# A change to a kernel

A Trainium2 kernel in Tile. Each change is traced through the code before it is run; then its result is given, and at the end why.

## The inputs

From the reference program:

~~~python
D_MODEL = 1024
BATCH = 1
SEQ = 512
DEPTH = 2
GRID_W = 64
CTX_LEN = 256
N_MIXERS = 4
QBLOCK = 128
ROPE_BASE = 10000.0
LN_EPS = 1e-5
RMS_EPS = 1e-6
NEG_INF = -1e30
DEEPNORM_ALPHA = (2.0 * DEPTH) ** 0.25
DEEPNORM_BETA = (8.0 * DEPTH) ** -0.25
MLA_HEADS = 16
MLA_NOPE_DIM = 64
MLA_ROPE_DIM = 32
MLA_V_DIM = 64
MLA_Q_LORA = 384
MLA_KV_LORA = 256
NA_HEADS = 16
NA_HEAD_DIM = 64
NA_ROWS = 8
NA_COLS = 16
NA_QCOLS = 16
NA_KCOLS = 32
DIFF_HEADS = 8
DIFF_HEAD_DIM = 64
SWA_HEADS = 16
SWA_KV_HEADS = 4
SWA_HEAD_DIM = 64
SWA_WINDOW = 128
FFN_HIDDEN = 2816
FFN_CONV = 3
kernel_name = 'hybrid_diffusion_prefix_trunk'
~~~

The reference program's inputs, by name, type and shape:

~~~text
x: float32 [1, 512, 1024]
c: float32 [1, 1024]
ctx: float32 [1, 256, 1024]
c_ctx: float32 [1024]
ada_w: float32 [2, 1024, 6144]
ada_b: float32 [2, 6144]
ln1_g: float32 [2, 1024]
ln1_b: float32 [2, 1024]
ln2_g: float32 [2, 1024]
ln2_b: float32 [2, 1024]
ffn_w_in: float32 [2, 1024, 5632]
ffn_conv_w: float32 [2, 3, 5632]
ffn_conv_b: float32 [2, 5632]
ffn_w_out: float32 [2, 2816, 1024]
mla_w_in: float32 [1, 1024, 672]
mla_q_norm: float32 [1, 384]
mla_kv_norm: float32 [1, 256]
mla_w_qb: float32 [1, 384, 1536]
mla_w_kvb: float32 [1, 256, 2048]
mla_w_o: float32 [1, 1024, 1024]
na_w_qkv: float32 [1, 1024, 3072]
na_rpb: float32 [1, 16, 15, 31]
na_w_o: float32 [1, 1024, 1024]
diff_w_qkv: float32 [0, 1024, 3072]
diff_lambda: float32 [0, 4, 64]
diff_subln: float32 [0, 128]
diff_w_o: float32 [0, 1024, 1024]
swa_w_qkv: float32 [0, 1024, 1536]
swa_sinks: float32 [0, 16]
swa_w_o: float32 [0, 1024, 1024]
~~~

## The kernel

This version passes the check below. Parts that the changes do not touch are left out, as marked.

~~~python
from contextlib import ExitStack
import concourse.bass as bass
import concourse.tile as tile
from concourse import mybir
from concourse.masks import make_identity
from concourse._compat import with_exitstack
F32 = mybir.dt.float32
F32R = mybir.dt.float32r
AF = mybir.ActivationFunctionType
ALU = mybir.AluOpType
AX = mybir.AxisListType
PSUM = bass.MemoryType.PSUM
DRAM = bass.MemoryType.DRAM
D = 1024
S = 512
C = 256
T = S + C
NH = 16
KD = D // 128
FC = 22
ALPHA = 4.0 ** 0.25
LN_EPS = 1e-5
RMS_EPS = 1e-6
MLA_SCALE = 96.0 ** -0.5
NA_SCALE = 64.0 ** -0.5
GEOM = (0, 1, 1, 2)
BAND = (0, 64, 192, 256)
NVK = ((0, 1), (6, 7), (7, 8), (2, 3))
RPB = 15 * 31
PAD = 32
def f(ap):
    return ap.bitcast(F32)
def chunks(ap, k):
    return ap.rearrange("p (k n) -> p k n", k=k)
@with_exitstack
def trunk(ctx, tc, x, cx, cc, ada_w, ada_b, vec, ln1_g, ln1_b, ln2_g, ln2_b, w_in, w_out, m_in, m_qb,
# ... lines 37 to 39 left out
    def pool(name, bufs=1, side=None, space=None):
        kw = {}
        if side:
            kw["side"] = side
        if space is not None:
            kw["space"] = space
        es = ExitStack()
        p = es.enter_context(tc.tile_pool(name=name, bufs=bufs, **kw))
        return p, es.close
# ... lines 49 to 58 left out
    def bank2(name):
        return pp.tile([128, 2, 512], F32, name=name, tag="sc", bufs=2)
    def bank(name, shape, tag="pj"):
        return pp.tile(shape, F32, name=name, tag=tag, bufs=2)
    vt = const.tile([128, vec.shape[1]], F32, name="vt")
    cct = const.tile([128, KD, 2], F32, name="cct")
    nc.sync.dma_start(cct, cc)
    nc.sync.dma_start(vt, vec)
    ident = const.tile([128, 128], F32, name="ident")
    make_identity(nc, ident)
    sil = const.tile([128, KD, 32], F32, name="sil")
    nc.vector.memset(sil, 0.0)
    nc.scalar.activation(sil[:, :, 0:2], cct, AF.Silu)
    mhalf = const.tile([128, 1], F32, name="mhalf")
    nc.vector.memset(mhalf, -0.5)
    fmp = const.tile([128, 2, 3, 2, 16], F32, name="fmp")
    comb = const.tile([128, 3, 2, 2, 8], F32, name="comb")
    QN, KN, LNV, CW, CB = 0, 3, 5, 5 + 64, 5 + 64 + 264
    def lnv(layer, which):
        return vt[:, LNV + (layer * 4 + which) * 8:LNV + (layer * 4 + which) * 8 + 8]
    gates = dram.tile([2, 2, 2, D], F32, name="gates")
    resid = dram.tile([3, T, D], F32, name="resid")
    rp = dram.tile([NH * RPB + 2 * PAD], F32, name="rp")
    zrow = const.tile([1, PAD], F32, name="zrow")
    nc.vector.memset(zrow, 0.0)
    def load(src, n=2048):
        raw = rawp.tile([128, 2048], F32, name="raw", tag="raw", bufs=2)
        last_load[0] = nc.sync.dma_start(raw[:, :n], src).ins
        return raw
    last_load = [None]
    def unit(src, n=2048, p=None, tag="w", bufs=3, eng="p", size=None):
        raw = load(src, n)
        p = p or stream
        hi = p.tile([128, size or 2048], F32R, name=tag + "h", tag=tag + "h", bufs=bufs)
        lo = p.tile([128, size or 2048], F32R, name=tag + "l", tag=tag + "l", bufs=bufs)
        for a in range(0, n, 1024):
            b = min(a + 1024, n)
            nc.scalar.copy(hi[:, a:b], raw[:, a:b])
        for i, a in enumerate(range(0, n, 512)):
            b = min(a + 512, n)
            e = nc.gpsimd if eng == "p" or (eng == "m" and i % 3 == 0) else nc.vector
            e.tensor_tensor(lo[:, a:b], raw[:, a:b], f(hi[:, a:b]), op=ALU.subtract)
        return hi, lo
    def mm3(ps, ah, al, bh, bl, start, stop):
        nc.tensor.matmul(ps, ah, bh, start=start, stop=False)
        nc.tensor.matmul(ps, ah, bl, start=False, stop=False)
        nc.tensor.matmul(ps, al, bh, start=False, stop=stop)
    ada_sb = {}
    def ada_begin(layer, g):
        sb = adap.tile([128, 512], F32, name="adasb", tag="adasb", bufs=1)
        src = bass.AP(tensor=ada_b.tensor, offset=ada_b.offset + (layer * 3 + g) * 2048,
                      ap=[[512, 4], [0, 32], [1, 512]])
        nc.sync.dma_start(sb, src)
        ada_sb[layer, g] = sb
    def ada_rows(layer, g, k0, k1):
        sb = ada_sb[layer, g]
        ps = bank("adaps", [128, 512])
        for k in range(k0, k1):
            raw = load(ada_w[layer, g, k])
            for j in range(4):
                nc.tensor.matmul(ps[32 * j:32 * j + 32, :], sil[:, k, :], raw[:, 512 * j:512 * j + 512],
                                 start=(k == k0), stop=(k == k1 - 1), tile_position=(0, 32 * j),
                                 skip_group_check=True)
        nc.vector.tensor_tensor(sb, ps, sb, op=ALU.add)
# ... lines 123 to 135 left out
    def ada_pieces():
        for layer, g in ((0, 1), (0, 2), (1, 0), (1, 1), (1, 2)):
            for k in range(0, KD, 2):
                def piece(layer=layer, g=g, k=k):
                    if k == 0:
                        ada_begin(layer, g)
                    ada_rows(layer, g, k, k + 2)
                yield piece
            yield lambda layer=layer, g=g: ada_end(layer, g)
    def combine(slot, layer, which, sc, sh):
        for s in range(2):
            a1 = small.tile([128, 8], F32, name="a1", tag="a1")
            nc.vector.tensor_scalar(a1, sc[:, s], 1.0, None, op0=ALU.add)
            nc.vector.tensor_tensor(comb[:, slot, s, 0], lnv(layer, which), a1, op=ALU.mult)
            nc.vector.tensor_tensor(a1, lnv(layer, which + 1), a1, op=ALU.mult)
            nc.vector.tensor_tensor(comb[:, slot, s, 1], a1, sh[:, s], op=ALU.add)
    def bcast(p, src, tag):
        t = p.tile([128, D], F32, name="bc_" + tag, tag=tag, bufs=1)
        nc.sync.dma_start(t, src.to_broadcast([128, D]))
        return t
    opool, close_o = pool("o0", side="left")
    o = opool.tile([128, 8, T], F32, name="o")
    cpool, close_c = pool("c0", side="right")
    cqh = cpool.tile([128, 3, T], F32R, name="cqh")
    cql = cpool.tile([128, 3, T], F32R, name="cql")
    ckh = cpool.tile([128, 2, T], F32R, name="ckh")
    ckl = cpool.tile([128, 2, T], F32R, name="ckl")
    kph = cpool.tile([128, T], F32R, name="kph")
    kpl = cpool.tile([128, T], F32R, name="kpl")
# ... lines 165 to 169 left out
    kct = p0.tile([128, 4, 2, 16], F32, name="kct")
# ... lines 171 to 173 left out
    def load_x(t):
        xt = p0.tile([128, D], F32, name="xt", tag="xt", bufs=2)
        nc.sync.dma_start(xt, x[t * 128:t * 128 + 128] if t < 4 else cx[(t - 4) * 128:(t - 4) * 128 + 128])
        for hf in range(2):
            tr = bank("xtr", [128, 4, 128], "tr")
            for i in range(4):
                k = hf * 4 + i
                nc.tensor.transpose(tr[:, i, :], xt[:, k * 128:k * 128 + 128], ident)
            nc.scalar.copy(xT[:, hf * 4:hf * 4 + 4, t * 128:t * 128 + 128], tr)
    load_x(0)
    load_x(1)
    for c0, c1 in ((0, 3), (3, 6), (6, 8)):
# ... lines 186 to 190 left out
    sc1 = p0.tile([128, 2, 8], F32, name="sc1")
    nc.vector.tensor_scalar(sc1, fmp[:, 0, 0, :, 8:16], 1.0, None, op0=ALU.add)
    sh1 = fmp[:, 0, 0, :, 0:8]
    for t in range(6):
# ... lines 195 to 199 left out
        ah, al = (p0.tile([128, KD, 128], F32R, name="a" + i, tag="a" + i, bufs=3) for i in "hl")
# ... lines 201 to 211 left out
        junk = p0.tile([128, 384], F32, name="junk", tag="junk", bufs=2)
        ss = small.tile([128, 2], F32, name="ss", tag="ss")
# ... lines 214 to 218 left out
        nt = p0.tile([128, 5, 128], F32, name="nt", tag="nt", bufs=2)
        nc.scalar.activation(nt[:, 0:3], pq, AF.Copy, scale=ss[:, 0:1])
        nc.scalar.activation(nt[:, 3:5], pk[:, :256], AF.Copy, scale=ss[:, 1:2])
        ke = p0.tile([128, 4, 32], F32, name="ke", tag="ke", bufs=2)
        if t < 4:
            x1, x2 = pk[:, 256:272], pk[:, 272:288]
            co, si = kct[:, t, 0], kct[:, t, 1]
            kw = p0.tile([128, 4, 16], F32, name="kw", tag="kw", bufs=2)
# ... lines 227 to 230 left out
            for i in range(4):
                nc.gpsimd.tensor_tensor(ke[:, i, 0:16], kw[:, 0], kw[:, 1], op=ALU.subtract)
                nc.gpsimd.tensor_tensor(ke[:, i, 16:32], kw[:, 2], kw[:, 3], op=ALU.add)
        else:
            nc.gpsimd.memset(ke, 0.0)
            nc.vector.tensor_copy(ke[:, 0], pk[:, 256:288])
            nc.vector.tensor_copy(ke[:, 2], pk[:, 256:288])
        t1 = bank("t1", [128, 4, 128], "tr")
        t2 = bank("t2", [128, 4, 128], "tr")
        for i in range(5):
            nc.tensor.transpose((t1 if i < 3 else t2)[:, i % 3, :], nt[:, i], ident)
        nc.tensor.transpose(t2[:, 2, :], ke.rearrange("p a b -> p (a b)"), ident)
        for i in range(5):
# ... lines 244 to 254 left out
    cst = p1.tile([128, 2, S], F32, name="cst")
    nc.sync.dma_start(cst, cs)
    kt = [[[p1.tile([128, T], F32R, name=f"k{par}{b}{n}") for n in "hl"] for par in range(2)] for b in range(2)]
    for b in range(2):
        for par, rows in ((0, slice(64, 128)), (1, slice(0, 64))):
            nc.gpsimd.tensor_copy(kt[b][par][0][rows], f(kph[rows]))
            nc.vector.tensor_copy(kt[b][par][1][rows], f(kpl[rows]))
    vts, qs, es, pts, wkv, wqb, raws = {}, {}, {}, {}, {}, {}, {}
    def w_load(g, which):
        src = m_kvb if which == "k" else m_qb
        for part in range(2 if which == "k" else 3):
            raw = p1.tile([128, 512], F32, name="wr", tag="wr", bufs=3)
            nc.sync.dma_start(raw, src[g, :, part * 512:part * 512 + 512])
            raws[g, which, part] = raw
    def w_split(g, which, part, eng=None):
        n = 1024 if which == "k" else 1536
        if part == 0:
            d = wkv if which == "k" else wqb
            d[g] = [p1.tile([128, n], F32R, name="w" + which + i, tag="w" + which + i, bufs=1) for i in "hl"]
        hi, lo = (wkv if which == "k" else wqb)[g]
        sl = slice(part * 512, part * 512 + 512)
        raw = raws[g, which, part]
        nc.scalar.copy(hi[:, sl], raw)
        (eng or nc.gpsimd).tensor_tensor(lo[:, sl], raw, f(hi[:, sl]), op=ALU.subtract)
    def v_tile(g, t, tag="pj"):
        kvh, kvl = wkv[g]
        tl = slice(t * 128, t * 128 + 128)
        ps = bank("vps", [128, 4, 64], tag)
        for c in range(2):
            b = c * 512 + 256
            mm3(ps, ckh[:, c, tl], ckl[:, c, tl], kvh[:, b:b + 256], kvl[:, b:b + 256], c == 0, c == 1)
        v = p1.tile([128, 4, 128], F32R, name="v", tag="v", bufs=9)
        nc.scalar.copy(v[:, :, 0:64], ps)
        nc.vector.tensor_tensor(v[:, :, 64:128], ps, f(v[:, :, 0:64]), op=ALU.subtract)
        vts[g, t] = v
    def k_part(hp, part, tag="pj"):
        a, n = ((0, 512), (512, 256))[part]
        kvh, kvl = wkv[hp // 2]
        ps = bank("kps", [128, 512], tag)
        for c in range(2):
            b = c * 512 + (hp % 2) * 128
            mm3(ps[:, :n], kvh[:, b:b + 128], kvl[:, b:b + 128], ckh[:, c, a:a + n], ckl[:, c, a:a + n],
                c == 0, c == 1)
        sides = ((0, slice(0, 64)), (1, slice(64, 128)))
        for par, rows in sides:
            nc.scalar.copy(kt[hp % 2][par][0][rows, a:a + n], ps[rows, :n])
# ... lines 301 to 303 left out
    def q_part(h, part, tag="pj"):
        a, n = ((0, 512), (512, 256))[part]
        qwh, qwl = wqb[h // 4]
        if part == 0:
            qs[h] = [p1.tile([128, m], F32R, name=nm, tag=nm, bufs=2)
                     for nm, m in (("rh", S), ("rl", S), ("qh", T), ("ql", T))]
        rh, rl, qh, ql = qs[h]
        ps = bank("qps", [128, 512], tag)
# ... lines 312 to 316 left out
        if part == 0:
            rt = p1.tile([128, S], F32, name="rt", tag="rt", bufs=1)
            nc.vector.tensor_tensor(rt, ps, cst[:, h % 2], op=ALU.mult)
            nc.scalar.copy(rh, rt)
            nc.gpsimd.tensor_tensor(rl, rt, f(rh), op=ALU.subtract)
        nc.vector.scalar_tensor_tensor(ql[:, a:a + n], ps[:, :n], MLA_SCALE, f(qh[:, a:a + n]), op0=ALU.mult,
                                       op1=ALU.subtract)
    def score(h, qg, i):
        rh, rl, qh, ql = qs[h]
        kh, kl = kt[h // 2 % 2][h % 2]
        n = T if qg < 2 else C
        tl = slice(qg * 256 + i * 128, qg * 256 + i * 128 + 128)
        ps = bank2("sc").rearrange("p a b -> p (a b)")
        if qg < 2:
            mm3(ps[:, 0:512], rh[:, tl], rl[:, tl], kh[:, 0:512], kl[:, 0:512], True, True)
        mm3(ps[:, n - 256:n], qh[:, tl], ql[:, tl], kh[:, 512:768], kl[:, 512:768], True, True)
        st = small.tile([128, 4], F32, name="st", tag="st", bufs=8)
        nc.vector.tensor_reduce(st[:, 0:1], ps[:, :n], axis=AX.X, op=ALU.max, negate=True)
        es[h, qg, i] = [p1.tile([128, T], F32, name="e", tag="e", bufs=4), st, ps, n]
    def expo(h, qg, i):
        e, st, ps, n = es[h, qg, i]
        nc.scalar.activation(e[:, :n], ps[:, :n], AF.Exp, bias=st[:, 0:1], scale=1.0, accum_out=st[:, 1:2])
    def unit_sum(h, qg, i):
        e, st, ps, n = es[h, qg, i]
        nc.vector.reciprocal(st[:, 2:3], st[:, 1:2])
        nc.gpsimd.tensor_scalar(e[:, :n], e[:, :n], st[:, 2:3], 1.0, op0=ALU.mult, op1=ALU.mult)
    def tran(h, qg, u):
        tr = bank("ptr", [128, 2, 256], "tr")
        for kk in range(2):
            for i in range(2):
                b = (u * 2 + kk) * 128
                nc.tensor.transpose(tr[:, kk, i * 128:i * 128 + 128], es[h, qg, i][0][:, b:b + 128], ident)
        ph = p1.tile([128, 2, 256], F32R, name="ph", tag="ph", bufs=4)
        pl = p1.tile([128, 2, 256], F32R, name="pl", tag="pl", bufs=4)
        pts[h, qg, u] = ph, pl, tr
    def tran_hi(h, qg, u):
        ph, pl, tr = pts[h, qg, u]
        nc.scalar.copy(ph, tr)
    def tran_lo(h, qg, u):
        ph, pl, tr = pts[h, qg, u]
        nc.vector.tensor_tensor(pl, tr, f(ph), op=ALU.subtract)
    pvs = {}
    def pval(h, qg, u):
        kp = 3 if qg < 2 else 1
        if u == 0:
            pvs[h, qg] = bank("pv", [128, 256], "pj")
        pv = pvs[h, qg]
        ph, pl, _ = pts[h, qg, u]
        for j, pt in ((0, ph), (1, pl)):
            for kk in range(2):
                t = u * 2 + kk if qg < 2 else 4 + kk
                nc.tensor.matmul(pv, vts[h // 4, t][:, h % 4, :], pt[:, kk], start=(u == 0 and j == 0 and kk == 0),
                                 stop=(u == kp - 1 and j == 1 and kk == 1))
    def pout(h, qg):
        pv = pvs[h, qg]
        rows = slice(64 * (h % 2), 64 * (h % 2) + 64)
        other = slice(64 * (1 - h % 2), 64 * (1 - h % 2) + 64)
        ot = p1.tile([128, 256], F32, name="ot", tag="ot", bufs=2)
        nc.scalar.copy(ot[rows], pv[other])
        nc.vector.tensor_tensor(o[rows, h // 2, qg * 256:qg * 256 + 256], pv[rows], ot[rows], op=ALU.add)
    pieces = ada_pieces()
    def ada():
        x_ = next(pieces, None)
        if x_:
            x_()
    def fills(h, qg):
        g, r, n = h // 4, h % 4, h + 1
        end = g == 3
        q0 = lambda: n < NH and q_part(n, 0)
        q1 = lambda: n < NH and q_part(n, 1)
        k0 = lambda: n < NH and k_part(n // 2, 0)
        k1 = lambda: n < NH and k_part(n // 2, 1)
        v = lambda t, gg=g + 1: (lambda: gg < 4 and v_tile(gg, t))
        wl = lambda w: (lambda: end or w_load(g + 1, w))
        ws = lambda w, p: (lambda: end or w_split(g + 1, w, p))
        return {(0, 0): ([v(4, g)], [v(5, g)], [q0]), (0, 1): ([q1], [], [ada]), (0, 2): ([ada], [], [ada]),
                (1, 0): ([q0], [q1], []), (1, 1): ([k0], [k1], [wl("k")]),
                (1, 2): ([ada], [ws("k", 0)], [ws("k", 1)]),
                (2, 0): ([q0], [q1], [wl("q")]), (2, 1): ([ada], [v(0)], [ws("q", 0)]),
                (2, 2): ([v(1), ws("q", 1)], [ada], [ws("q", 2)]),
                (3, 0): ([q0], [q1], []), (3, 1): ([k0], [k1], []), (3, 2): ([ada], [v(2)], [v(3)])}[r, qg]
# ... lines 398 to 412 left out
    def run(items):
        for x_ in items:
            x_()
    order = [(h, qg) for h in range(NH) for qg in range(3)]
    for n, cur in enumerate(order + [None]):
        prev = order[n - 1] if n else None
        un = 0 if prev is None else (3 if prev[1] < 2 else 1)
        f1, f2, f3 = fills(*cur) if cur else ([], [], [])
        if cur:
            score(*cur, 0)
            expo(*cur, 0)
        run(carry)
        carry = []
        run(f1)
        if prev:
            tran(*prev, 0)
# ... lines 429 to 438 left out
        if un > 1:
            tran_lo(*prev, 1)
        run(f2)
        if cur:
            unit_sum(*cur, 1)
# ... lines 444 to 451 left out
        if un > 1:
            carry = [lambda p_=prev: pval(*p_, 2), lambda p_=prev: pout(*p_)]
        elif prev:
            pout(*prev)
# ... lines 456 to 461 left out
    ctx.callback(close_stream)
    for slot, layer, which, pc, ph_ in ((0, 0, 0, 2, 1), (1, 0, 2, 0, 0), (2, 1, 0, 2, 1)):
        src = layer + (slot == 1)
        sc = fmp[:, src, pc, :, 8 * (slot == 1):8 * (slot == 1) + 8]
        sh = fmp[:, src, ph_, :, (0 if slot == 1 else 8):(8 if slot == 1 else 16)]
        combine(slot, layer, which, sc, sh)
    def norm(z):
        st = small.tile([128, 2, 6], F32, name="bn", tag="bn")
        for i in range(2):
            nc.vector.bn_stats(st[:, i], z[:, 512 * i:512 * i + 512])
        mv = small.tile([128, 2], F32, name="mv", tag="mv")
        nc.vector.bn_aggr(mv, st)
        rs = small.tile([128, 1], F32, name="rs", tag="rs")
        nc.vector.tensor_scalar(rs, mv[:, 1:2], LN_EPS, None, op0=ALU.add)
        nc.gpsimd.tensor_tensor(rs, rs, mhalf, op=ALU.pow)
        nc.vector.tensor_scalar(z, z, mv[:, 0:1], rs, op0=ALU.subtract, op1=ALU.mult)
    def to_features(z, t, s, slot, dst, wp):
        dh, dl = dst[s]
        ft = wp.tile([128, D], F32, name="ft", tag="ut1" if slot == 1 else "ft", bufs=2)
        ft = chunks(ft, KD)
        for hf in range(2):
# ... lines 483 to 486 left out
            for i in range(4):
                k = hf * 4 + i
                nc.scalar.activation(ft[:, k], tr[:, i, :], AF.Identity, bias=comb[:, slot, s, 1, k:k + 1],
                                     scale=comb[:, slot, s, 0, k:k + 1])
        if slot == 1 and t < 4:
            src = ft.rearrange("p k (h n) -> p k h n", h=8)
            dh, dl = (w[:, 0].rearrange("p k (h t n) -> p t k h n", h=8, t=4)[:, t] for w in (dh, dl))
        else:
            c0 = (t - 4 * s) * 128
            m = dh.shape[3]
            src, dh, dl = ft, *(w[:, c0 // m, :, c0 % m:c0 % m + 128] for w in (dh, dl))
        nc.scalar.copy(dh, src)
        nc.gpsimd.tensor_tensor(dl, src, f(dh), op=ALU.subtract)
    apool, close_a = pool("ap", side="right")
    ctx.callback(close_a)
    def new_a(slot):
        r = [[apool.tile([128, KD * n], F32R, name=f"a{s}{i}", tag=f"a{s}{i}", bufs=1) for i in "hl"]
             for s, n in (("x", S), ("c", C))]
        return [[w.rearrange("p (s k n) -> p s k n", s=1 if i or slot == 1 else 2, k=KD) for w in p]
                for i, p in enumerate(r)]
    def cols(a, k, c0, n):
        s = int(c0 >= S)
        c0 -= s * S
        m = a[s][0].shape[3]
        if n > m:
            return [w[:, :, k, :] for w in a[s]]
        return [w[:, c0 // m, k, c0 % m:c0 % m + n] for w in a[s]]
    def by_block(eng, dram_rows, t, sb, store):
        for r in range(2):
            ap = bass.AP(tensor=dram_rows.tensor, offset=dram_rows.offset + (t * 128 + r * 8) * D,
                         ap=[[16 * D, 8], [D, 8], [1, D]])
            if store:
                eng.dma_start(ap, sb[64 * r:64 * r + 64])
            else:
                eng.dma_start(sb[64 * r:64 * r + 64], ap)
    def affine(p, g, b):
        eg, eb = bcast(p, g, "eg"), bcast(p, b, "eb")
        nc.gpsimd.tensor_scalar(eg, eg, ALPHA, 1.0, op0=ALU.mult, op1=ALU.mult)
        nc.gpsimd.tensor_scalar(eb, eb, ALPHA, 1.0, op0=ALU.mult, op1=ALU.mult)
        return eg, eb
    def wide(src, xw, eng):
        raw = load(src)
        nc.scalar.copy(xw[0], raw)
        eng.tensor_tensor(xw[1], raw, f(xw[0]), op=ALU.subtract)
        return xw
    def split_rows(o, c0, c1, tl, oh, ol, eng):
        nc.scalar.copy(oh, o[:, c0:c1, tl])
        eng.tensor_tensor(ol, o[:, c0:c1, tl], f(oh), op=ALU.subtract)
        return [(oh[:, c], ol[:, c]) for c in range(c1 - c0)]
    def out_mm(pss, part, us, c):
        wh, wl = us[c // 2]
        for hf in range(2):
            b = (c % 2) * 1024 + hf * 512
            mm3(pss[:, hf], *part, wh[:, b:b + 512], wl[:, b:b + 512], c == 0, c == 7)
    def mixer_out(layer, slot, o, w_o, nt, wl=None, us=None, parts=None, ps0=None):
        wp, close_wp = pool(f"wo{layer}", side="right" if layer else "left")
        wl = wl or wp
        parts = parts or {}
        if us is None:
            xw = wp.tile([128, 2048], F32R, name="xwh"), wp.tile([128, 2048], F32R, name="xwl")
            us = [unit(w_o[u], eng="m") for u in range(3)]
            us.append(wide(w_o[3], xw, nc.vector))
        g1 = [bcast(wl, gates[layer, 0, s:s + 1], f"g1{s}") for s in range(2 if nt > 4 else 1)]
        e1 = affine(wp, ln2_g[0:1], ln2_b[0:1]) if layer else None
        dst = new_a(slot)
        for t in range(nt):
            s = int(t >= 4)
            tl = slice(t * 128, t * 128 + 128)
            xt = wp.tile([128, D], F32, name="xr", tag="xr", bufs=2)
            if layer == 0:
                nc.sync.dma_start(xt, x[t * 128:t * 128 + 128] if t < 4 else cx[(t - 4) * 128:(t - 4) * 128 + 128])
            else:
                by_block(nc.gpsimd, resid[1], t, xt, False)
                nc.vector.tensor_tensor(xt, xt, e1[0], op=ALU.mult)
                nc.gpsimd.tensor_tensor(xt, xt, e1[1], op=ALU.add)
            if t not in parts:
                oh = wl.tile([128, 8, 128], F32R, name="oh", tag="oh", bufs=2)
                ol = wl.tile([128, 8, 128], F32R, name="ol", tag="ol", bufs=2)
                parts[t] = split_rows(o, 0, 8, tl, oh, ol, nc.vector)
            z = wp.tile([128, D], F32, name="z", tag="z", bufs=2)
            pss = ps0 if t == 0 and ps0 is not None else bank2("yps")
            for c in range(8):
                if parts[t][c] is not None:
                    out_mm(pss, parts[t][c], us, c)
            for hf in range(2):
                hs = slice(hf * 512, hf * 512 + 512)
                ps = pss[:, hf]
                nc.vector.tensor_tensor(z[:, hs], ps, g1[s][:, hs], op=ALU.mult)
                if layer == 0:
                    nc.vector.scalar_tensor_tensor(z[:, hs], xt[:, hs], ALPHA, z[:, hs], op0=ALU.mult,
                                                   op1=ALU.add)
                else:
                    nc.vector.tensor_tensor(z[:, hs], xt[:, hs], z[:, hs], op=ALU.add)
            norm(z)
            to_features(z, t, s, slot, dst, wp)
            if layer == 0 and t < 4:
                by_block(nc.sync, resid[0], t, z, True)
            else:
                nc.sync.dma_start(resid[layer * 2, tl], z)
        close_wp()
        return dst
    def ffn(layer, a_in, nt, out_slot, groups):
        n_tok = nt * 128
        wp, close_wp = pool(f"ff{layer}", side="left")
        g2 = [bcast(wp, gates[layer, 1, s:s + 1], f"g2{s}") for s in range(2 if nt > 4 else 1)]
        acc = wp.tile([128, nt, D], F32, name="acc")
        hp, close_hp = pool(f"fh{layer}", side="left")
        hs_, e2 = {}, []
        def up(c):
            wh, wl = unit(w_in[layer, c], eng="m" if c < 3 else "p")
            cw = vt[:, CW + (layer * FC + c) * 6:CW + (layer * FC + c) * 6 + 6]
            cb = vt[:, CB + (layer * FC + c) * 2:CB + (layer * FC + c) * 2 + 2]
            pl = bank2("u")
            segs = [(0, 512, [pl[:, 0], pl[:, 1]])]
            if nt > 4:
                pc = bank("uc", [128, 512])
                segs.append((512, 256, [pc[:, 0:256], pc[:, 256:512]]))
            ut = [(wp if i else hp).tile([128, D if i else n_tok], F32, name=f"ut{i}", tag=f"ut{i}", bufs=2)[:, :n_tok]
                  for i in range(2)]
            for a, n, ps in segs:
                m = 256 if layer and c < 2 else n
                for h0 in range(0, n, m):
                    for i in (1, 0):
                        for k in range(KD):
                            b = k * 256 + i * 128
                            mm3(ps[i][:, h0:h0 + m], wh[:, b:b + 128], wl[:, b:b + 128],
                                *cols(a_in, k, a + h0, m), k == 0, k == KD - 1)
                for i in (1, 0):
# ... lines 615 to 617 left out
                    nc.vector.scalar_tensor_tensor(u[:, 1:], p[:, :n - 1], cw[:, 3 * i:3 * i + 1], u[:, 1:],
                                                   op0=ALU.mult, op1=ALU.add)
                    nc.vector.scalar_tensor_tensor(u[:, :n - 1], p[:, 1:], cw[:, 3 * i + 2:3 * i + 3],
                                                   u[:, :n - 1], op0=ALU.mult, op1=ALU.add)
            nc.scalar.activation(ut[1], ut[1], AF.Silu)
            if layer == 0:
                hm = hp.tile([128, n_tok], F32, name="hm", tag="hm", bufs=1)
# ... lines 625 to 632 left out
            hh = hp.tile([128, n_tok], F32R, name="hh", tag="hh", bufs=4)
            hl = hp.tile([128, n_tok], F32R, name="hl", tag="hl", bufs=4)
            nc.scalar.copy(hh, hm)
            nc.vector.tensor_tensor(hl, hm, f(hh), op=ALU.subtract)
            hs_[c] = hh, hl
        wo = {}
        def fold(t, eg, eb):
            s = int(t >= 4)
            a = acc[:, t]
            rt = wp.tile([128, D], F32, name="rr", tag="rr", bufs=2)
            nc.gpsimd.dma_start(rt, resid[layer * 2, t * 128:t * 128 + 128])
            nc.gpsimd.tensor_tensor(a, a, g2[s], op=ALU.mult)
            nc.vector.tensor_tensor(rt, rt, eg, op=ALU.mult)
            nc.gpsimd.tensor_tensor(a, a, eb, op=ALU.add)
            nc.gpsimd.tensor_tensor(a, a, rt, op=ALU.add)
        def down(gi):
            c0, c1 = groups[gi]
            last = gi == len(groups) - 1
            ws = {}
            for c in range(c0, c1, 2):
                ws[c] = unit(w_out[layer, c // 2])
            if last:
                a2 = new_a(out_slot) if out_slot is not None else None
            for t in range(nt):
                s = int(t >= 4)
                tl = slice(t * 128, t * 128 + 128)
                a = acc[:, t]
                pl = bank2("ops") if last else None
                for hf in range(2):
                    sl = slice(hf * 512, hf * 512 + 512)
                    ps = pl[:, hf] if last else bank("ops", [128, 512], "tr")
                    for c in range(c0, c1):
                        hh, hl = hs_[c]
                        wh, wl = ws[c - (c - c0) % 2]
                        b = ((c - c0) % 2) * 1024 + hf * 512
                        mm3(ps, hh[:, tl], hl[:, tl], wh[:, b:b + 512], wl[:, b:b + 512], c == c0, c == c1 - 1)
                    if gi == 0:
                        nc.scalar.copy(a[:, sl], ps)
                    elif not last:
                        nc.vector.tensor_tensor(a[:, sl], ps, a[:, sl], op=ALU.add)
                    else:
                        nc.vector.tensor_tensor(ps, ps, g2[s][:, sl], op=ALU.mult)
                        nc.vector.tensor_tensor(a[:, sl], ps, a[:, sl], op=ALU.add)
                if last:
                    norm(a)
                    if out_slot is not None:
                        to_features(a, t, s, out_slot, a2, wp)
                        if t < 4:
                            nc.gpsimd.dma_start(resid[1, tl], a)
                    else:
                        nc.vector.tensor_tensor(a, a, e2[0][0], op=ALU.mult)
                        nc.vector.tensor_tensor(a, a, e2[0][1], op=ALU.add)
                        nc.sync.dma_start(out[tl], a)
            if gi == len(groups) - 2:
                e1 = affine(wp, ln1_g[layer:layer + 1], ln1_b[layer:layer + 1])
                for t in range(nt):
                    fold(t, *e1)
                if out_slot is None:
                    e2.append((bcast(wp, ln2_g[layer:layer + 1], "eg"), bcast(wp, ln2_b[layer:layer + 1], "eb")))
            return a2 if last else None
        done = 0
        res = None
        for c in range(FC):
            up(c)
            while done < len(groups) and (groups[done][1] <= c or c == FC - 1):
                res = down(done)
                done += 1
        close_hp()
        keep = pool("vp", side="right") if layer == 0 else None
        close_wp()
        return res, keep
    GR0 = [(i, i + 2) for i in range(0, 18, 2)] + [(18, 22)]
    a2 = mixer_out(0, 0, o, m_o, 6)
    close_o()
    a3, (vp, close_vp) = ffn(0, a2, 6, 1, GR0)
    o1pool, close_o1 = pool("o1", side="left")
    o = o1pool.tile([128, 8, S], F32, name="on")
    p5, close_p5 = pool("p5", side="left")
    p4, close_p4 = pool("p4", side="left")
    nc.sync.dma_start(rp[0:PAD], zrow[0, :])
    nc.sync.dma_start(rp[PAD + NH * RPB:], zrow[0, :])
    nc.sync.dma_start(rp[PAD:PAD + NH * RPB], n_rpb)
    mt = p4.tile([128, 3, 2, 32], F32, name="mt")
    nc.sync.dma_start(mt, msk)
    vb, nw, qsc, kks, qq, bms, sx, px, pvn = {}, {}, {}, {}, {}, {}, {}, {}, {}
    us, parts = [], []
    def n_unit(u):
        if u < 12:
            nw[u] = unit(n_qkv[u], eng="m" if u < 2 else "p")
        elif u < 15:
            us.append(unit(n_o[u - 12]))
        else:
            us.append(wide(n_o[3], [apool.tile([128, KD * C], F32R, name="ac" + i, tag="ac" + i, bufs=1) for i in "hl"],
                           nc.gpsimd))
    def n_part(c0, c1):
        p, tag = (vp, "vn") if c1 <= 4 else (vp, "qs")
        hl = [p.tile([128, 4, 128], F32R, name=tag, tag=tag, bufs=12 if tag == "vn" else 2)[:, :c1 - c0]
              for i in range(2)]
        parts.extend(split_rows(o, c0, c1, slice(0, 128), *hl, nc.gpsimd))
    def n_v(g, t):
        wh, wl = nw[3 * g]
        ps = bank("vps", [128, 4, 64])
        for k in range(KD):
            mm3(ps, *cols(a3, k, t * 128, 128), wh[:, k * 256:k * 256 + 256], wl[:, k * 256:k * 256 + 256],
                k == 0, k == KD - 1)
        v = vp.tile([128, 4, 128], F32R, name="vn", tag="vn", bufs=12)
        nc.scalar.copy(v[:, :, 0:64], ps)
        nc.vector.tensor_tensor(v[:, :, 64:128], ps, f(v[:, :, 0:64]), op=ALU.subtract)
        vb[g, t] = v
    def n_voff(g, i):
        v = vp.tile([128, 4, 128], F32R, name="vn", tag="vn", bufs=12)
        nc.vector.tensor_copy(v[0:64], f(vb[g, i][64:128]))
        nc.scalar.copy(v[64:128], f(vb[g, i + 1][0:64]))
        vb[g, 6 + i] = v
    def n_q(p):
        wh, wl = nw[3 * (p // 2) + 1 + p % 2]
        ps = bank("qp", [128, 512])
        for k in range(KD):
            mm3(ps, wh[:, k * 256:k * 256 + 128], wl[:, k * 256:k * 256 + 128], *cols(a3, k, 0, S),
                k == 0, k == KD - 1)
        q = vp.tile([128, 512], F32, name="qs", tag="qs", bufs=2)
        nc.scalar.activation(q, ps, AF.Copy, scale=NA_SCALE)
        qsc[p] = q
    def n_k(p, part):
        a, n = ((0, 512), (512, 256))[part]
        wh, wl = nw[3 * (p // 2) + 1 + p % 2]
        if part == 0:
            kks[p] = [p4.tile([128, T], F32R, name=f"kk{i}", tag=f"kk{i}", bufs=2) for i in range(2)]
        ps = bank("kp", [128, 512])
        for k in range(KD):
            b = k * 256 + 128
            mm3(ps[:, :n], wh[:, b:b + 128], wl[:, b:b + 128], *cols(a3, k, a, n), k == 0, k == KD - 1)
        for i in range(2):
            me = slice(64 * i, 64 * i + 64)
            nc.scalar.copy(kks[p][i][me, a:a + n], ps[me, :n])
        for i in range(2):
            me, ot = slice(64 * i, 64 * i + 64), slice(64 - 64 * i, 128 - 64 * i)
            nc.vector.tensor_tensor(kks[p][i][ot, a:a + n], ps[me, :n], f(kks[p][i][me, a:a + n]),
                                    op=ALU.subtract)
    def n_build(h):
        i = h % 2
        me, ot = slice(64 * i, 64 * i + 64), slice(64 - 64 * i, 128 - 64 * i)
        q1 = p4.tile([128, 512], F32R, name=f"q1{i}", tag=f"q1{i}", bufs=1)
        q2 = p4.tile([128, 512], F32R, name=f"q2{i}", tag=f"q2{i}", bufs=1)
        q = qsc[h // 2]
        nc.scalar.copy(q1[me], q[me])
        nc.scalar.copy(q1[ot], q[me])
        nc.vector.tensor_tensor(q2[me], q[me], f(q1[me]), op=ALU.subtract)
        nc.vector.tensor_copy(q2[ot], f(q2[me]))
        qq[h] = q1, q2
    def n_bias(h):
        br = p4.tile([128, 272], F32, name="br", tag="br", bufs=2)
        for hb in range(2):
            src = bass.AP(tensor=rp.tensor, offset=rp.offset + PAD + (h + 1) * RPB - 7 * 31 - 265 + 1 + 8 * hb,
                          ap=[[31, 8], [1, 8], [1, 265]])
            nc.sync.dma_start(br[64 * hb:64 * hb + 64, 0:265], src)
        bms[h] = []
        for gm in range(3):
            bm = p4.tile([128, 256], F32, name=f"bm{gm}", tag=f"bm{gm}", bufs=2 if gm == 1 else 1)
            w = br[:, 248 + 8 * gm:]
            src = bass.AP(tensor=w.tensor, offset=w.offset, ap=[w.ap[0], [-8, 4], [-31, 8], [-1, 8]])
            dst = bm.rearrange("p (a m c) -> p a m c", a=4, m=8)
            mv = [mt[:, gm, i].rearrange("p (a c) -> p a c", a=4).unsqueeze(2).to_broadcast([128, 4, 8, 8])
                  for i in range(2)]
            nc.gpsimd.tensor_tensor(dst, src, mv[0], op=ALU.mult)
            nc.gpsimd.tensor_tensor(dst, dst, mv[1], op=ALU.add)
            bms[h].append(bm)
    def n_score(h, jj):
        q1, q2 = qq[h]
        kk = kks[h // 2][h % 2]
        ps = bank2("scn")
        st = small.tile([128, 12], F32, name="sn", tag="sn", bufs=4)
        for i in range(2):
            j = 2 * jj + i
            qa, qb = q1[:, j * 128:j * 128 + 128], q2[:, j * 128:j * 128 + 128]
            for c0, rhs in ((256, kk[:, 512:768]), (0, kk[:, BAND[j]:BAND[j] + 256])):
                nc.tensor.matmul(ps[:, i, c0:c0 + 256], qa, rhs, start=True, stop=False)
                nc.tensor.matmul(ps[:, i, c0:c0 + 256], qb, rhs, start=False, stop=True)
            nc.vector.tensor_reduce(st[:, i:i + 1], ps[:, i, 256:512], axis=AX.X, op=ALU.max)
            nc.vector.tensor_tensor_reduce(ps[:, i, 0:256], ps[:, i, 0:256], bms[h][GEOM[j]], 1.0, st[:, i:i + 1],
                                           ALU.add, ALU.max, st[:, 2 + i:3 + i])
            nc.vector.tensor_scalar(st[:, 4 + i:5 + i], st[:, 2 + i:3 + i], -1.0, None, op0=ALU.mult)
        es_ = []
        for i in range(2):
            e = p5.tile([128, 512], F32, name="en", tag="en", bufs=4)
            nc.scalar.activation(e, ps[:, i], AF.Exp, bias=st[:, 4 + i:5 + i], scale=1.0, accum_out=st[:, 6 + i:7 + i])
            es_.append(e)
        for i in range(2):
            nc.vector.reciprocal(st[:, 8 + i:9 + i], st[:, 6 + i:7 + i])
            nc.gpsimd.tensor_scalar(es_[i], es_[i], st[:, 8 + i:9 + i], 1.0, op0=ALU.mult, op1=ALU.mult)
        sx[h, jj] = es_
    def n_tran(h, jj, i):
        tr = bank("trn", [128, 4, 128], "tr")
        for c in range(4):
            nc.tensor.transpose(tr[:, c, :], sx[h, jj][i][:, c * 128:c * 128 + 128], ident)
        pt = p5.tile([128, 4, 2, 128], F32R, name="pt", tag="pt", bufs=2)
        nc.scalar.copy(pt[:, :, 0], tr)
        nc.vector.tensor_tensor(pt[:, :, 1], tr, f(pt[:, :, 0]), op=ALU.subtract)
        px[h, jj, i] = pt
    def n_pv(h, jj, i):
        if i == 0:
            pvn[h, jj] = bank("pvn", [128, 2, 256])
        keys = NVK[2 * jj + i] + (4, 5)
        for c in range(4):
            nc.tensor.matmul(pvn[h, jj][:, i, :], vb[h // 4, keys[c]][:, h % 4, :], px[h, jj, i][:, c],
                             start=(c == 0), stop=(c == 3))
    def n_out(h, jj):
        pv = pvn[h, jj]
        rows = slice(64 * (h % 2), 64 * (h % 2) + 64)
        other = slice(64 - 64 * (h % 2), 128 - 64 * (h % 2))
        ot = p5.tile([128, 2, 256], F32, name="otn", tag="otn", bufs=1)
        nc.scalar.copy(ot[rows], pv[other])
        nc.vector.tensor_tensor(ot[rows], pv[rows], ot[rows], op=ALU.add)
        dst = o[rows, h // 2, :].rearrange("p (r b c) -> p b r c", r=8, b=8)
        for j in range(2):
            jb = 2 * (2 * jj + j)
            nc.gpsimd.tensor_tensor(dst[:, jb:jb + 2],
                                    ot[rows, j, 0:128].rearrange("p (b r c) -> p b r c", b=2, r=8),
                                    ot[rows, j, 128:256].rearrange("p (b r c) -> p b r c", b=2, r=8),
                                    op=ALU.add)
    n_unit(0)
    n_unit(1)
    for t in range(4):
        n_v(0, t)
    n_q(0)
    n_k(0, 0)
    n_k(0, 1)
    n_bias(0)
    n_unit(2)
    n_build(0)
    steps = [(h, jj) for h in range(NH) for jj in range(2)]
    for n, cur in enumerate(steps + [None]):
        prev = steps[n - 1] if n else None
        f1, f2 = [], []
        if cur:
            h, jj = cur
            g, r, p = h // 4, h % 4, h // 2 + 1
            if jj == 0:
                if h + 1 < NH:
                    f2.append(lambda h=h: n_bias(h + 1))
            else:
                if h + 1 < NH:
                    f2.append(lambda h=h: n_build(h + 1))
            if r == 0 and jj == 0:
                f1 += [lambda g=g: n_v(g, 4), lambda g=g: n_v(g, 5)]
                f2 += [lambda g=g, i=i: n_voff(g, i) for i in range(3)]
            if p < 8:
                if r % 2 == 0 and jj == 0:
                    f1.append(lambda p=p: n_q(p))
                if r % 2 == 0 and jj == 1:
                    f1.append(lambda p=p: n_k(p, 0))
                if r % 2 == 1 and jj == 0:
                    f1.append(lambda p=p: n_k(p, 1))
            if r >= 2 and g < 3:
                f2.append(lambda g=g, t=2 * (r - 2) + jj: n_v(g + 1, t))
            if (r, jj) in ((0, 1), (1, 0), (2, 0)):
                f2.append(lambda u=3 * g + 3 + r: n_unit(u))
            if (h, jj) == (14, 0):
                f2.append(lambda: n_part(0, 4))
            if (h, jj) == (14, 1):
                f2.append(lambda: n_unit(15))
            if (h, jj) == (15, 0):
                f2.append(lambda: n_part(4, 7))
            n_score(*cur)
        else:
            close_p4()
            ps0 = bank2("yps")
            for c in range(4):
                out_mm(ps0, parts[c], us, c)
            f1 += [lambda c=c: out_mm(ps0, parts[c], us, c) for c in range(4, 7)]
        if prev:
            n_tran(*prev, 0)
            n_tran(*prev, 1)
        run(f1)
        if prev:
            n_pv(*prev, 0)
            n_pv(*prev, 1)
            n_out(*prev)
        run(f2)
    tap("on", o)
    wl, close_wl = pool("wl", side="left")
    oh, ol = (wl.tile([128, 1, 128], F32R, name="p7" + i) for i in "hl")
    last = split_rows(o, 7, 8, slice(0, 128), oh, ol, nc.vector)
    close_vp()
    a4 = mixer_out(1, 2, o, n_o, 4, wl, us, {0: [None] * 7 + last}, ps0)
    close_wl()
    close_p5()
    close_o1()
    ffn(1, a4, 4, None, GR0)
def layout(i):
    import numpy as np
    g = lambda n: np.asarray(i[n])
    con = np.ascontiguousarray
    col = lambda v: v.reshape(-1, 128).T
    r = {}
    r["x"] = con(g("x").reshape(S, D))
    r["cx"] = con(g("ctx").reshape(C, D))
    r["cc"] = con(np.stack([g("c").reshape(KD, 128).T, g("c_ctx").reshape(KD, 128).T], -1))
    r["ada_w"] = con(g("ada_w").reshape(2, KD, 128, 3, 2048).transpose(0, 3, 1, 2, 4))
    r["ada_b"] = con(g("ada_b"))
    v = [col(g("mla_q_norm")[0]), col(g("mla_kv_norm")[0])]
    for l in range(2):
        v += [col(g(n)[l]) for n in ("ln1_g", "ln1_b", "ln2_g", "ln2_b")]
    for l in range(2):
        v.append(g("ffn_conv_w")[l].reshape(3, 2, FC, 128).transpose(3, 2, 1, 0).reshape(128, -1))
    for l in range(2):
        v.append(g("ffn_conv_b")[l].reshape(2, FC, 128).transpose(2, 1, 0).reshape(128, -1))
    r["vec"] = con(np.concatenate(v, 1))
    for n in ("ln1_g", "ln1_b", "ln2_g", "ln2_b"):
# ... lines 942 to 954 left out
    w = g("na_w_qkv")[0].reshape(KD, 128, 3, D)
    us = []
    for u in range(4):
        us.append(w[:, :, 2, 256 * u:256 * u + 256])
        for p in (2 * u, 2 * u + 1):
            us.append(np.concatenate([w[:, :, 0, 128 * p:128 * p + 128], w[:, :, 1, 128 * p:128 * p + 128]], -1))
    r["n_qkv"] = con(np.stack(us).transpose(0, 2, 1, 3)).reshape(12, 128, 2048)
    r["n_rpb"] = con(g("na_rpb").reshape(NH, RPB)[:, ::-1]).reshape(-1)
    r["n_o"] = con(g("na_w_o")[0].reshape(4, 2, 128, D).transpose(0, 2, 1, 3)).reshape(4, 128, 2048)
    t = np.arange(S)
    inv = np.float32(10000.0) ** (-np.arange(8, dtype=np.float32) / 8)
# ... lines 966 to 983 left out
ORDER = ["x", "cx", "cc", "ada_w", "ada_b", "vec", "ln1_g", "ln1_b", "ln2_g", "ln2_b", "w_in", "w_out", "m_in",
         "m_qb", "m_kvb", "m_o", "n_qkv", "n_rpb", "n_o", "cs", "kcs", "msk"]
def kernel(**inputs):
    import numpy as np
# ... lines 988 to 991 left out
    args = [nc.dram_tensor(n, arrays[n].shape, mybir.dt.from_np(arrays[n].dtype), kind="ExternalInput").ap()
            for n in ORDER]
    out = nc.dram_tensor("out", (S, D), F32, kind="ExternalOutput").ap()
    with tile.TileContext(nc, schedule_with_timeline_sim=True) as tc:
        trunk(tc, *args, out)
    r = run_bass_kernel_spmd(nc, [{n: arrays[n] for n in ORDER}], core_ids=[0])
    return np.asarray(r.results[0]["out"]).reshape(1, S, D)
~~~

## The check

Each version is built for the chip and then run in the instruction-level simulator with its race detector on. The run must end, and the outputs must be finite and agree with the reference within bounds. A version can fail by a data race, a semaphore race, a deadlock, NaN or inf, wrong values, a read of memory that it has not written, or a refusal by the build. The simulator fills memory that was never written with NaN and refuses most reads of bytes that still belong to an earlier tile. Tile gives a tile its slot at its first write; tiles of one tag take their slots in the order in which the code first writes them, while other ready work may be reordered; a deadlock over slots is found when the kernel is built.

## Change 1, to the kernel above

~~~diff
--- before.py
+++ after.py
@@ -538,7 +538,7 @@
         for hf in range(2):
             b = (c % 2) * 1024 + hf * 512
             mm3(pss[:, hf], *part, wh[:, b:b + 512], wl[:, b:b + 512], c == 0, c == 7)
-    def mixer_out(layer, slot, o, w_o, nt, wl=None, us=None, parts=None, ps0=None):
+    def mixer_out(layer, slot, o, w_o, nt, wl=None, us=None, parts=None, banks=None):
         wp, close_wp = pool(f"wo{layer}", side="right" if layer else "left")
         wl = wl or wp
         parts = parts or {}
@@ -564,7 +564,7 @@
                 ol = wl.tile([128, 8, 128], F32R, name="ol", tag="ol", bufs=2)
                 parts[t] = split_rows(o, 0, 8, tl, oh, ol, nc.vector)
             z = wp.tile([128, D], F32, name="z", tag="z", bufs=2)
-            pss = ps0 if t == 0 and ps0 is not None else bank2("yps")
+            pss = banks[t] if banks and t in banks else bank2("yps")
             for c in range(8):
                 if parts[t][c] is not None:
                     out_mm(pss, parts[t][c], us, c)
@@ -715,7 +715,7 @@
     mt = p4.tile([128, 3, 2, 32], F32, name="mt")
     nc.sync.dma_start(mt, msk)
     vb, nw, qsc, kks, qq, bms, sx, px, pvn = {}, {}, {}, {}, {}, {}, {}, {}, {}
-    us, parts = [], []
+    us, parts, ends = [], {0: [], 1: []}, []
     def n_unit(u):
         if u < 12:
             nw[u] = unit(n_qkv[u], eng="m" if u < 2 else "p")
@@ -724,23 +724,23 @@
         else:
             us.append(wide(n_o[3], [apool.tile([128, KD * C], F32R, name="ac" + i, tag="ac" + i, bufs=1) for i in "hl"],
                            nc.gpsimd))
-    def n_part(c0, c1):
+    def n_part(t, c0, c1):
         p, tag = (vp, "vn") if c1 <= 4 else (vp, "qs")
-        hl = [p.tile([128, 4, 128], F32R, name=tag, tag=tag, bufs=12 if tag == "vn" else 2)[:, :c1 - c0]
+        hl = [p.tile([128, 4, 128], F32R, name=tag, tag=tag, bufs=13 if tag == "vn" else 2)[:, :c1 - c0]
               for i in range(2)]
-        parts.extend(split_rows(o, c0, c1, slice(0, 128), *hl, nc.gpsimd))
+        parts[t] += split_rows(o, c0, c1, slice(t * 128, t * 128 + 128), *hl, nc.gpsimd)
     def n_v(g, t):
         wh, wl = nw[3 * g]
         ps = bank("vps", [128, 4, 64])
         for k in range(KD):
             mm3(ps, *cols(a3, k, t * 128, 128), wh[:, k * 256:k * 256 + 256], wl[:, k * 256:k * 256 + 256],
                 k == 0, k == KD - 1)
-        v = vp.tile([128, 4, 128], F32R, name="vn", tag="vn", bufs=12)
+        v = vp.tile([128, 4, 128], F32R, name="vn", tag="vn", bufs=13)
         nc.scalar.copy(v[:, :, 0:64], ps)
         nc.vector.tensor_tensor(v[:, :, 64:128], ps, f(v[:, :, 0:64]), op=ALU.subtract)
         vb[g, t] = v
     def n_voff(g, i):
-        v = vp.tile([128, 4, 128], F32R, name="vn", tag="vn", bufs=12)
+        v = vp.tile([128, 4, 128], F32R, name="vn", tag="vn", bufs=13)
         nc.vector.tensor_copy(v[0:64], f(vb[g, i][64:128]))
         nc.scalar.copy(v[64:128], f(vb[g, i + 1][0:64]))
         vb[g, 6 + i] = v
@@ -781,7 +781,7 @@
         nc.vector.tensor_copy(q2[ot], f(q2[me]))
         qq[h] = q1, q2
     def n_bias(h):
-        br = p4.tile([128, 272], F32, name="br", tag="br", bufs=2)
+        br = p4.tile([128, 272], F32, name="br", tag="br", bufs=1)
         for hb in range(2):
             src = bass.AP(tensor=rp.tensor, offset=rp.offset + PAD + (h + 1) * RPB - 7 * 31 - 265 + 1 + 8 * hb,
                           ap=[[31, 8], [1, 8], [1, 265]])
@@ -846,10 +846,10 @@
         dst = o[rows, h // 2, :].rearrange("p (r b c) -> p b r c", r=8, b=8)
         for j in range(2):
             jb = 2 * (2 * jj + j)
-            nc.gpsimd.tensor_tensor(dst[:, jb:jb + 2],
+            ends[:] = [nc.gpsimd.tensor_tensor(dst[:, jb:jb + 2],
                                     ot[rows, j, 0:128].rearrange("p (b r c) -> p b r c", b=2, r=8),
                                     ot[rows, j, 128:256].rearrange("p (b r c) -> p b r c", b=2, r=8),
-                                    op=ALU.add)
+                                    op=ALU.add).ins]
     n_unit(0)
     n_unit(1)
     for t in range(4):
@@ -888,18 +888,20 @@
             if (r, jj) in ((0, 1), (1, 0), (2, 0)):
                 f2.append(lambda u=3 * g + 3 + r: n_unit(u))
             if (h, jj) == (14, 0):
-                f2.append(lambda: n_part(0, 4))
+                f2.append(lambda: n_part(0, 0, 4))
             if (h, jj) == (14, 1):
                 f2.append(lambda: n_unit(15))
             if (h, jj) == (15, 0):
-                f2.append(lambda: n_part(4, 7))
+                f2.append(lambda: n_part(0, 4, 7))
+                f2.append(lambda: n_part(1, 0, 4))
             n_score(*cur)
         else:
             close_p4()
-            ps0 = bank2("yps")
+            pss = {t: bank2("yps") for t in range(2)}
             for c in range(4):
-                out_mm(ps0, parts[c], us, c)
-            f1 += [lambda c=c: out_mm(ps0, parts[c], us, c) for c in range(4, 7)]
+                out_mm(pss[0], parts[0][c], us, c)
+            f1 += [lambda t=t, c=c: out_mm(pss[t], parts[t][c], us, c) for t, c0, c1 in ((0, 4, 7), (1, 0, 4))
+                   for c in range(c0, c1)]
         if prev:
             n_tran(*prev, 0)
             n_tran(*prev, 1)
@@ -911,10 +913,15 @@
         run(f2)
     tap("on", o)
     wl, close_wl = pool("wl", side="left")
-    oh, ol = (wl.tile([128, 1, 128], F32R, name="p7" + i) for i in "hl")
-    last = split_rows(o, 7, 8, slice(0, 128), oh, ol, nc.vector)
+    for t in range(2):
+        c0 = len(parts[t])
+        hl = [wl.tile([128, 8 if t else 1, 128], F32R, name="o" + i, tag=f"o{i}" if t else f"p{i}", bufs=t + 1)
+              for i in "hl"]
+        hl = [w[:, :8 - c0] for w in hl]
+        parts[t] = [None] * c0 + split_rows(o, c0, 8, slice(t * 128, t * 128 + 128), *hl, nc.vector)
     close_vp()
-    a4 = mixer_out(1, 2, o, n_o, 4, wl, us, {0: [None] * 7 + last}, ps0)
+    with tc.issue_after(ends[0]):
+        a4 = mixer_out(1, 2, o, n_o, 4, wl, us, parts, pss)
     close_wl()
     close_p5()
     close_o1()
~~~

### Trace

1. The hunks, in order.
   - `mixer_out` takes `banks` in place of `ps0`, and its PSUM pick becomes `banks[t] if banks and t in banks`.
   - `parts` becomes a dict for row tiles 0 and 1, and `ends` is a new list.
   - `n_part` takes `t`, which picks the columns of `o`. Tag `vn` goes from 12 to 13 slots in three places.
   - Tag `br` goes from 2 slots to 1.
   - `n_out` keeps the `.ins` of its last GpSimd add in `ends`.
   - `n_part(1, 0, 4)` is added at step (15, 0).
   - The tail makes two `yps` tiles (tag `sc`) and runs chunks 0 to 3 of row tile 1 early.
   - After the loop, pool `wl` holds the remaining rows of both row tiles. `mixer_out` runs under `tc.issue_after(ends[0])`.

2. Names and indices. `n_part(0, 0, 4)` gives `parts[0]` four entries, and `n_part(0, 4, 7)` makes seven. `n_part(1, 0, 4)` gives `parts[1]` four. After the loop `c0` is 7 and 4, and `[None] * c0 + split_rows(o, c0, 8, ...)` makes both lists eight long. In `mixer_out` row tile 0 runs chunk 7 and row tile 1 runs chunks 4 to 7, so every chunk is multiplied exactly once. The lambdas bind `t` and `c` as defaults. Rows 2 and 3 are absent from `parts` and are split inside `mixer_out` as before.

3. Shapes. For `t=1` the `wl` tile is [128, 8, 128] cut to [128, 4, 128], and the source is `o[:, 4:8, 128:256]`: equal. For `t=0`, [128, 1, 128] meets `o[:, 7:8, 0:128]`. The `vn` tiles of `n_part` are [128, 4, 128] against `o[:, 0:4, 128:256]`. Both engines used in `split_rows` work SBUF to SBUF here, so no PSUM operand reaches GpSimd.

4. Is `o` complete when `n_part(1, 0, 4)` reads it? Chunks 0 to 3 are heads 0 to 7, whose `n_out` calls were traced many steps before (15, 0). The `wl` splits read chunks 4 to 7 after the loop, hence after `n_out` of (15, 1). Tile orders both by the tile's accesses.

5. `vn` slots. Each group writes nine tiles: four prefetched, two at (4g, 0), three by `n_voff`. Four groups take numbers 0 to 35, and `n_part` takes 36 to 39. With 13 slots, tile n needs n-12 of the earlier tiles to be finished with.
   - First trips: 9 to 12 take slots never used.
   - Middle: `n_v(1, 4)` is tile 13 and waits for tile 0, `vb[0, 0]`, last read by `n_pv(3, 0, 0)`, traced one step earlier. Tile 14 waits for `vb[0, 1]`, whose last reader is also in (3, 0). Tiles 15 to 17 wait for `vb[0, 6]` to `vb[0, 8]`, read last by `n_pv` of (3, 0) and of (3, 1), both of which precede `f2` in that step.
   - Last: 36 to 39 wait for 20 to 23, all of group 2 and finished with head 11.
   
   With 12 slots tile 39 would have waited for tile 27, `vb[3, 0]`; its last reader is `n_pv(15, 0, 0)`, later than the `n_part` call. The thirteenth slot removes that.

6. `br` with one slot: can its DMA wait on something behind it? `n_bias(h + 1)` is traced in `f2` of (h, 0). Its DMA waits for the three GpSimd reads in `n_bias(h)`. The last of these writes `bm2`, also single-slot, and waits for `n_score(h-1, 1)`, already traced. That score needs earlier queries, keys, weights and bias tiles, whose loads stand earlier on the sync queue. All of the chain was traced before that DMA, so no cycle forms; overlap is all that is lost. The columns read are 16 to 264, inside the 265 loaded.

7. PSUM tag `sc`, two slots of two banks. `pss[0]` takes the slot of score (15, 0), `pss[1]` that of (15, 1). `pss[1]` waits for the two `AF.Exp` reads of (15, 1). Its first matmul stands in `f1`, after the `n_tran` calls, which need those same exponentials. Nothing else asks for `sc` before row tile 2 in `mixer_out`. That request waits for row tile 0's z reads, which need only chunk 7, traced earlier. Two slots suffice.

8. Do the longer-open groups lose sums? Each `pss[t][:, hf]` is 512 fp32, one whole bank. The Trainium skill's PSUM page says a matmul with `first_mm` clears the written bits of the bank it writes, in the 32-partition quadrants it writes, and no others. Four distinct banks hold four groups, while `n_pv` and `n_tran` use tags `pj` and `tr`. `c == 0` starts once per bank and `c == 7` comes in `mixer_out`. The interleaving preserves each sum.

9. Lifetimes. `close_vp()` follows every traced use of the `vn` and `qs` parts, because all those matmuls were in the loop's tail. Pool `wo1`, opened later on the right, depends on that release. In `wl`, tag `oh` serves row tiles 1, 2 and 3 on two slots; row 3 waits for row 1's matmuls, which precede it. `ph` and `pl` there have one tile each.

10. `issue_after`. `ends[0]` is the GpSimd add of `n_out(15, 1)`, j=1. GpSimd work traced by `mixer_out` gets an ordering edge towards it. That add depends on `n_pv`, the scalar copy and the vector add of (15, 1), none of which needs anything from `mixer_out`. The edge is added to the data edges and replaces none; no cycle.

11. Space in bytes at the neighbourhood stage.
    - stream 49152, raw 16384, `apool` 49152, `o` 16384.
    - `vp` 13 × 2048 + 2 × 2048 = 30720; `p5` 8192 + 8192 + 2048 = 18432.
    - `p4`: 768 + 12288 + 8192 + 1088 + 4096 = 26432.
    
    Sum 206656. The printed constants add about 4600 and `small` several hundred, near 211.8 thousand against 212992 (the SBUF page's 208 KiB). The lines that open those pools are left out, so the total is not exact. Net growth is 2048 - 1088 = 960, and the `br` cut is what keeps it under. At the tail `wl` (about 21 KiB, with the same tags and sizes as before) replaces `p4`, so the larger `vp` beside it stays below the earlier peak.

12. Weighing. No fault was met. The riskiest access is the early start of `pss[1]` with sources in `vn` tiles 38 and 39; it is closed by `bufs=13` and by the whole-bank layout of `bank2`. The residual doubt is the tight space total and the builder's handling of the ordering edge. The forecast is a pass.

Verdict before the run: it passes the check (chance of passing: 82 in 100).

### Result

The version passed the check.

## Why change 1 passed

A near version read memory that it had not written, or went out of bounds:

~~~text
RuntimeError: Attempt to read data for psum tensor yps_13748 (id: 754) accessed memory that's potentially conflicting with
  - yps_13571 (line 60, id: 748)
~~~

From that version to this one:

~~~diff
--- before.py
+++ after.py
@@ -539,5 +539,5 @@
             b = (c % 2) * 1024 + hf * 512
             mm3(pss[:, hf], *part, wh[:, b:b + 512], wl[:, b:b + 512], c == 0, c == 7)
-    def mixer_out(layer, slot, o, w_o, nt, wl=None, us=None, parts=None, ps=None):
+    def mixer_out(layer, slot, o, w_o, nt, wl=None, us=None, parts=None, banks=None):
         wp, close_wp = pool(f"wo{layer}", side="right" if layer else "left")
         wl = wl or wp
@@ -565,5 +565,5 @@
                 parts[t] = split_rows(o, 0, 8, tl, oh, ol, nc.vector)
             z = wp.tile([128, D], F32, name="z", tag="z", bufs=2)
-            pss = ps[t] if ps and t in ps else bank2("yps")
+            pss = banks[t] if banks and t in banks else bank2("yps")
             for c in range(8):
                 if parts[t][c] is not None:
~~~

The two early `yps` tiles must reach row tiles 0 and 1 in `mixer_out`. The loop there rebinds a local, `ps = pss[:, hf]`. In this version the parameter is `banks`, which no printed line of `mixer_out` assigns, so `pss = banks[t] if banks and t in banks else bank2("yps")` finds the dict at each `t`. Row tile 1 continues in `pss[1]`, where chunks 0 to 3 already stand.

The near version called the parameter `ps`. Row tile 0 took its bank correctly, then the `hf` loop left a PSUM slice in `ps`, so row tile 1 no longer tested the dict. Likely the test failed and a fresh `yps` was made. For row tile 1 chunks 4 to 7 only have matmuls with `c == 0` false, so nothing starts a sum there. The message says a read of `yps_13748` conflicted with `yps_13571`, both `yps` tiles; that the latter is one of the two early tiles is likely, as the message gives only names, ids and line 60, the line in `bank2` that makes every such tile. How an access pattern answers `t in ps` is not printed.

The deciding rule is Python scoping, read from the code. The remaining orderings rest on traced accesses and on whole-bank groups, as the PSUM page describes `first_mm`.

On a chip. No chip run of this version is shown, and a pass in the simulator leaves that open.

The trace in hindsight. The pass was reached by sound checks: step 5 on the slots and steps 7 and 8 on the banks. Step 2 tested the indices of `parts` but not whether the new parameter name is rebound inside `mixer_out`, which is what broke the near version.

Step 6 is false in "The columns read are 16 to 264": the start is 248 + 8·`gm` and the steps go back 24 + 217 + 7 = 248, so columns 0 to 264 are read, still inside 265.

Step 11 recounts to 206656 and 4568 of constants; its "the `br` cut is what keeps it under" rests on left-out pool lines. Its "with the same tags" is false for row tile 0's pair in `wl`, which was untagged under the names `p7h` and `p7l` and now has tags `ph` and `pl`; the sizes do match. The result settles the fit and the build's acceptance of the `issue_after` edge.

To carry over. When a change turns a parameter into a per-iteration lookup, check that no line of the loop body assigns that same name, since the first trip would work and the second would not.
